# A change to a kernel

A Trainium2 kernel in raw Bass. Each change is traced through the code before it is run; then its result is given, and at the end why.

## The inputs

From the reference program:

~~~python
D_MODEL = 1024
BATCH = 1
SEQ = 512
DEPTH = 1
DEC_BATCH = 8
DEC_SEQ = 1
PAST_LEN = 2048
PAGE_SIZE = 128
N_META = 16
HA = 8
DK_A = 128
DV_A = 128
D_A = HA * DV_A
D_QKV_A = 3 * D_A
CONV_W = 4
CHUNK = 64
HB = 8
DH_B = 128
D_B = HB * DH_B
Q_BLOCK = 128
SB_SCALE = DH_B ** -0.5
D_FF = (((8 * D_MODEL + 2) // 3 + 255) // 256) * 256
D_IN = D_QKV_A + D_A + 2 * HA + 3 * D_B + 2 * D_MODEL
EPS = 1e-6
F32 = jnp.float32
kernel_name = 'hybrid_gdn_stickbreaking_decode_step'
_drawn_inputs = setup_inputs
def setup_inputs(seed: int = 0) -> dict:
    key = jax.random.key(seed)
    ks = jax.random.split(key, 24)
    n_pages = PAST_LEN // PAGE_SIZE
    n_phys = (DEC_BATCH * n_pages * 5 + 3) // 4
    def nrm(k, shape, s):
        return jax.random.normal(k, shape, F32) * s
    page_table = jax.random.permutation(ks[6], n_phys)[:DEC_BATCH * n_pages].reshape(
        DEC_BATCH, n_pages).astype(jnp.int32)
    return {
        'x_prompt': nrm(ks[0], (BATCH, SEQ, D_MODEL), 1.0),
        'x_sample': nrm(ks[1], (DEC_BATCH, DEC_SEQ, D_MODEL), 1.0),
        'cache_k': nrm(ks[2], (DEPTH, n_phys, PAGE_SIZE, HB, DH_B), 1.0),
        'cache_v': nrm(ks[3], (DEPTH, n_phys, PAGE_SIZE, HB, DH_B), 1.0),
        'state_rec': nrm(ks[4], (DEPTH, DEC_BATCH, HA, DK_A, DV_A), 0.1),
        'state_conv': nrm(ks[5], (DEPTH, DEC_BATCH, CONV_W - 1, D_QKV_A), 1.0),
        'page_table': page_table,
        'meta_tokens': nrm(ks[7], (N_META, D_MODEL), 1.0),
        'norm_mix': 1.0 + nrm(ks[8], (DEPTH, D_MODEL), 0.01),
        'w_in': nrm(ks[9], (DEPTH, D_MODEL, D_IN), D_MODEL ** -0.5),
        'conv_w': nrm(ks[10], (DEPTH, CONV_W, D_QKV_A), CONV_W ** -0.5),
        'a_log': jnp.log(jax.random.uniform(ks[11], (DEPTH, HA), F32, 1.0, 16.0)),
        'dt_bias': -4.0 + nrm(ks[12], (DEPTH, HA), 0.5),
        'gdn_norm': 1.0 + nrm(ks[13], (DEPTH, DV_A), 0.01),
        'sb_bias': -6.0 + nrm(ks[21], (DEPTH, HB), 0.5),
        'w_pa': nrm(ks[14], (DEPTH, D_A, D_MODEL), D_A ** -0.5),
        'w_pb': nrm(ks[15], (DEPTH, D_B, D_MODEL), D_B ** -0.5),
        'w_o': nrm(ks[16], (DEPTH, D_MODEL, D_MODEL), D_MODEL ** -0.5),
        'norm_ffn': 1.0 + nrm(ks[17], (DEPTH, D_MODEL), 0.01),
        'w_ffn_in': nrm(ks[18], (DEPTH, D_MODEL, 2 * D_FF), D_MODEL ** -0.5),
        'w_ffn_out': nrm(ks[19], (DEPTH, D_FF, D_MODEL), D_FF ** -0.5),
        'norm_final': 1.0 + nrm(ks[20], (D_MODEL,), 0.01),
    }
def setup_inputs(seed=0):
    import zlib
    import numpy as np
    out = dict(_drawn_inputs(seed))
    spreads = {}
    factors = {'norm_mix': 3.907, 'gdn_norm': 8.0, 'sb_bias': 8.0, 'norm_ffn': 8.0, 'norm_final': 5.915}
    for name, (base, spread) in spreads.items():
        noise = np.random.default_rng([zlib.crc32(name.encode()), seed]).standard_normal(out[name].shape)
        drawn = base * np.exp(spread * noise) if base else spread * noise
        out[name] = __import__('jax').numpy.asarray(drawn.astype(out[name].dtype))
    for name, factor in factors.items():
        out[name] = (out[name] * factor).astype(out[name].dtype)
    return out
~~~

## The kernel

This version passes the check below. Parts that the changes do not touch are left out, as marked.

~~~python
from contextlib import ExitStack
import concourse.bass as bass
from concourse import mybir
F32 = mybir.dt.float32
F32R = mybir.dt.float32r
I32 = mybir.dt.int32
ALU = mybir.AluOpType
ACT = mybir.ActivationFunctionType
AX = mybir.AxisListType
P = 128
D = 1024
KT = D // P
META, SEQ, DB = 16, 512, 8
LP = META + SEQ
TOKENS = LP + DB
# ... lines 16 to 18 left out
LAST = TOKENS - 4 * P
LASTP = LP - 4 * P
H = 8
PAGES, PAGE = 16, 128
CW = 4
D_FF = 2816
FT = D_FF // P
SCALE = float(P) ** -0.5
EPS = 1e-6
NQKV = 24
SEGS = 9
RING = 4
# ... lines 31 to 47 left out
T_AB, T_Q, T_SEG = 0, 1, 9
T_PB = T_SEG + SEGS * KT
T_O = T_PB + KT
# ... lines 51 to 57 stand in the diff
    if T_FI <= t < T_FO:
        return "act" if (t - T_FI) % 2 == 0 else "dve"
    return "act"
READ_COUNT = []
# ... lines 62 to 70 stand in the diff
             (1, 128, 528, 1, 0), (4, 512, 528, 1, 400),
# ... lines 72 to 74 left out
SB_ALL = 1344
def sb_at(kt, q):
# ... lines 77 to 96 stand in the diff
        K_ISSUE[_s, 2 * _q] = K_ISSUE.get((_s, 2 * _q), []) + _pages[_half:]
# ... lines 98 to 111 left out
QUAD_TILES = [41, 42, 43, 44, 44, 45, 45, 46, 46, 47] + [i for i in range(8 * 6, 8 * 8 + 7) if i != 8 * 7 + 3]
QUAD_AT = {}
for _n, _t in enumerate(QUAD_TILES):
# ... lines 115 to 126 left out
for _n in range(N_QUAD):
    _m = quad_before(_n)
    _t = 8 * 5 if _m is None else QUAD_TILES[_m] + 1
    QUAD_ISSUE.setdefault(max(_t, max(QUAD_ISSUE, default=0)), []).append(_n)
LAST_QUAD = {QUAD_TILES[n]: quad_of(n)[0] for n in range(QUADS - 1, N_QUAD, QUADS)}
SUM_V_AT = {t + 1: b for t, b in LAST_QUAD.items()}
def fr(v):
    return v.bitcast(F32R)
def build(nc, io):
    with ExitStack() as ctx:
# ... lines 137 to 142 left out
        def sem(name):
            return ctx.enter_context(nc.semaphore(name))
        ps = ctx.enter_context(nc.psum_tensor("ps", [P, 8, 512], F32))
        xn, xn2 = twins("xn", [P, KT, TOKENS])
        obT, obT2 = twins("obT", [P, H, TOKENS])
        wring, wring2 = twins("wring", [P, RING, KT * P])
        kring, kring2 = twins("kring", [P, RING, D])
        vring, vring2 = twins("vring", [P, RING, D])
        qv, qv2 = twins("qv", [P, 4, D])
        qbc, qbc2 = qv[:, 0:2, :], qv2[:, 0:2, :]
        vacc, vacc2 = qv[:, 2:4, :], qv2[:, 2:4, :]
        rows, rows2 = twins("rows", [P, D])
        qrow = rows[0:DB, :]
        dz = sb("dz", [P, 4, P])
        de = sb("de", [P, P])
        dsp = sb("dsp", [P, P])
        dsuf = sb("dsuf", [P, 2, P])
        dw = sb("dw", [P, DB, P])
        ident = sb("ident", [P, P])
        ones = sb("ones", [P, P])
# ... lines 163 to 176 left out
        abT = rows[32:32 + 2 * H, 0:TOKENS]
        R, R2 = twins("R", [P, 21056])
        def at(o, *shape):
            n = 1
            for s in shape:
                n *= s
            v = R[:, o:o + n]
            if len(shape) == 2:
                v = v.rearrange("p (a b) -> p a b", a=shape[0])
            return v
        A8 = KT * TOKENS
# ... lines 188 to 194 left out
        qbT = at(0, H, TOKENS)
# ... lines 196 to 205 left out
        cT = at(0, NQKV, TOKENS)
        oaT = at(0, H, TOKENS)
        G0 = 3 * A8
# ... lines 209 to 213 left out
        vrows = vring[:, :, :].rearrange("p a n -> p (a n)")
        knorm = [vrows[:, 512 * i:512 * i + 512] for i in range(4)]
# ... lines 216 to 222 stand in the diff
        Lm = {32: in_heads(kring, 2), 64: in_heads(kring, 3)}
        gm, QL, DC, O, osq = slot(6), slot(7), [in_heads(qbc, 0), slot(2)], in_heads(qbc, 1), slot(3)
        vnb, S = in_heads(vacc, 0), in_heads(vacc, 1)
        Tm = [in_heads(vring, 2), in_heads(vring, 0)]
        Um = [in_heads(vring, 3), in_heads(vring, 1)]
# ... lines 228 to 235 stand in the diff
        x4dram = nc.dram_tensor("x4dram", [H, 256], F32).ap()
        cvt = vacc[:, 1, 64:64 + NQKV * DB].rearrange("p (n b) -> p n b", b=DB)
# ... lines 238 to 240 left out
        obdram = nc.dram_tensor("obdram", [P, H, 512], F32).ap()
# ... lines 242 to 246 left out
        xs1, xs1_end = at(0, TT - 1, D), at(4 * A8 + 2 * TOKENS, D)
        gtmp = at(0, 2, TOKENS)
# ... lines 249 to 256 stand in the diff
        def cut(buf, n, o=0):
            return [buf[:, o + i * TOKENS:o + (i + 1) * TOKENS] for i in range(n)]
# ... lines 259 to 262 left out
        def kept_all(views):
            return [v[:, META:TOKENS] for v in views]
        m_full, x_full, h_full = (kept_all(v) for v in low_parts(obT, R, kring, qbc, vacc, lvl, rows))
        m_lo, x_lo, h_lo = (kept_all(v) for v in low_parts(obT2, R2, kring2, qbc2, vacc2, lvl2, rows2))
# ... lines 267 to 273 stand in the diff
        sq2, rstd2 = obT[:, 0:2, :], obT[:, 2, :]
        small = sb("small", [P, 11, 40])
        gt, bt, gP, eG, eR, eL, nbG, tmp1, tmp2, eal = (small[:, i, :] for i in range(10))
# ... lines 277 to 282 left out
        epsc = sb("epsc", [P, 1])
# ... lines 284 to 297 stand in the diff
        dve_read = sem("dve_read")
        k_used, v_used = sem("k_used"), sem("v_used")
        xt_ready, xt_a, xt_d = sem("xt_ready"), sem("xt_a"), sem("xt_d")
        sq_ready, sq_used = sem("sq_ready"), sem("sq_used")
        ms_ready, rt_ready, rc_ready, xn_ready = sem("ms_ready"), sem("rt_ready"), sem("rc_ready"), sem("xn_ready")
        par_t, par_c, cb_c = sem("par_t"), sem("par_c"), sem("cb_c")
        qr_t, qr_c, qd_out, qb_in = sem("qr_t"), sem("qr_c"), sem("qd_out"), [sem("qb_in0"), sem("qb_in1")]
# ... lines 305 to 312 left out
        s_msp, s_c, s_arg, s_marg, s_w, s_av, s_o = (sem(n) for n in ("s_msp", "s_c", "s_arg", "s_marg", "s_w", "s_av", "s_o"))
# ... lines 314 to 320 stand in the diff
        x_zero, x_st, x_ok, x_out, x4_out = sem("x_zero"), sem("x_st"), sem("x_ok"), sem("x_out"), sem("x4_out")
        tu_zero, u4_in = sem("tu_zero"), sem("u4_in")
        tu_in = [sem(f"tu_in{i}") for i in range(4)]
        n_sq, n_ss, n_act, n_dve, n_tt = (sem(n) for n in ("n_sq", "n_ss", "n_act", "n_dve", "n_tt"))
        nrow = rows[64:64 + H, 0:LP]
        co_t, co_c = sem("co_t"), sem("co_c")
        ab_t, ab_d, ab_a, ab_p, ab_row, ab_m = (sem(n) for n in ("ab_t", "ab_d", "ab_a", "ab_p", "ab_row", "ab_m"))
        g_pe, g_act, g_dve, g_pool = (sem(n) for n in ("g_pe", "g_act", "g_dve", "g_pool"))
# ... lines 329 to 335 stand in the diff
        a_full, a_hi, a_lo = sem("a_full"), sem("a_hi"), sem("a_lo")
        def slot_value(n):
            return 16 * (n // RING + 1)
        pieces = weight_pieces()
        def done(t):
            return piece_of(t) + (3 if t >= T_FO else 1)
        def wait_read(eng, t):
            eng.wait_ge(act_read if reader(t) == "act" else dve_read, READ_COUNT[t])
        def w_load(sp, p):
            name, col, k0, k1, n = pieces[p]
            if p >= RING:
                sp.wait_ge(w_used, p - RING + 1)
            dst = wring[:, p % RING, :].rearrange("p (k n) -> p k n", k=KT)[:, 0:k1 - k0, 0:n]
            src = io[name][k0 * P:k1 * P, col:col + n].rearrange("(k p) n -> p k n", p=P)
# ... lines 350 to 366 stand in the diff
            else:
                act.wait_ge(dve_read, READ_COUNT[T_FI + 2 * (i - 2 * KT) + 1])
            nc.scalar.activation(fr(dst), src, ACT.Copy).then_inc(a_hi, 1)
# ... lines 370 to 372 left out
        def gate_hi(dst, src):
            nc.scalar.activation(fr(dst), src, ACT.Copy).then_inc(g_hi, 1)
        def gate_lo(dve, i, hi, full, lo):
            dve.wait_ge(g_hi, i + 1)
            nc.vector.tensor_tensor(fr(lo), full, hi, ALU.subtract).then_inc(g_lo, 1)
        def sampled_columns(views):
            return [v[:, KEPT - DB:KEPT] for v in views]
        def w_block(p, k):
            return wring[:, p % RING, :].rearrange("p (k n) -> p k n", k=KT)[:, k, 0:pieces[p][4]]
# ... lines 382 to 435 left out
        def _(sp):
# ... lines 437 to 450 left out
            sp.dma_start(prow[3 * KT:3 * KT + 1, :], io["gdn_norm"]).then_inc(par_in, 16)
            sp.dma_start(crow[0:CW * NQKV, :], io["conv_w"]).then_inc(par_in, 16)
            sp.dma_start(alog[:, :], io["a_log"].to_broadcast([P, H])).then_inc(par_in, 16)
            sp.dma_start(dtb[:, :], io["dt_bias"].to_broadcast([P, H])).then_inc(par_in, 16)
            sp.dma_start(sbb[:, :], io["sb_bias"].to_broadcast([P, H])).then_inc(par_in, 16)
# ... lines 456 to 480 stand in the diff
                    sp.wait_ge(v_used, quad_before(n) + 1)
                ring = (vring, kring)[quad_ring(n)]
                for i in range(4):
                    row = page_row(b, 4 * g + i)
# ... lines 485 to 552 left out
            for s in range(SEGS):
                for j in range(KT):
                    t = s * KT + j
                    if 2 <= s < 5:
                        for b, p in K_ISSUE.get((s, j), []):
                            k_page(b, p)
                    if T_SEG + t + 3 < T_O:
                        w_load(sp, T_SEG + t + 3)
                    if t == 0:
# ... lines 562 to 575 stand in the diff
# ... lines 576 to 586 left out
                if s == 1:
                    for i in range(2 * H):
                        for b, p in K_PAGES["att", i]:
                            k_page(b, p)
                        if i == 0:
# ... lines 592 to 598 stand in the diff
# ... lines 599 to 622 left out
        def _(pe):
# ... lines 624 to 636 left out
            def square_sums(u):
                a = META if u else 0
                n = (TOKENS - a) // 2
                for k in range(KT):
                    pe.wait_ge(sq_ready, KT * u + k + 1)
                    sq_u = (sq, sq1, sq2)[u]
                    for i in range(2):
# ... lines 644 to 678 stand in the diff
                    last.then_inc(w_used, 1)
# ... lines 680 to 815 left out
            def q_columns():
                pe.wait_ge(n_act, 1)
                for t in range(TT):
                    n = chunk(t)
                    m = tr(ps[0:n, 7, 8 * t:8 * t + 8], nrow[:, t * P:t * P + n], ident[64:64 + H, 64:64 + H])
# ... lines 821 to 834 stand in the diff
                pe.wait_ge(ab_row, 32)
                mm(ps[:, 7, 384:512], ones[0:1, :], srow[0:1, :], start=True, stop=True).then_inc(ab_m, 1)
# ... lines 837 to 1013 left out
            tr(ps[:, 6, P:P + 96], crow[0:96, :], ident[0:96, 0:96]).then_inc(par_t, 1)
# ... lines 1015 to 1017 left out
            for n in range(NQKV):
# ... lines 1019 to 1045 stand in the diff
                        if s == 5:
# ... lines 1047 to 1053 left out
                        cumulate(SUMS_AT[s, j])
# ... lines 1055 to 1060 stand in the diff
                    if 2 <= u <= 5:
# ... lines 1062 to 1117 left out
        def _(act):
# ... lines 1119 to 1162 left out
            def attend():
# ... lines 1164 to 1180 left out
                for h in range(H):
                    act.wait_ge(s_marg, h + 1)
                    go(zs[h % 3], zs[h % 3], ACT.Exp).then_inc(s_w, 1)
# ... lines 1184 to 1190 stand in the diff
                go(y, y, ACT.Silu).then_inc(cs_done, 1)
# ... lines 1192 to 1214 left out
            def q_square(h):
# ... lines 1216 to 1218 left out
                go(qsq[h % 3], cT[:, h, 0:LP], ACT.Square).then_inc(n_sq, 1)
            def q_rows():
                act.wait_ge(n_ss, H)
                nc.scalar.copy(halves(nrow), ps[0:H, 6:8, 0:LP // 2]).then_inc(n_act, 1)
            def sampled_norm():
# ... lines 1224 to 1230 stand in the diff
                go(nr_s, ps[:, 5, 0:P], ACT.Sqrt, bias=epsc[:, :]).then_inc(n_act, 1)
                act.wait_ge(n_dve, 3)
                go(nr_t, nr_q, ACT.Sqrt, bias=epsc[:, :]).then_inc(n_act, 1)
            def decays():
                act.wait_ge(par_in, 16 * 8)
                go(eal[:, 0:H], alog[:, :], ACT.Exp).then_inc(ab_a, 1)
                act.wait_ge(ab_d, AB_X)
                go(tmp2, tmp1, ACT.Abs).then_inc(ab_a, 1)
                act.wait_ge(ab_a, 2)
                go(tmp2, tmp2, ACT.Exp, scale=-1.0).then_inc(ab_a, 1)
                act.wait_ge(ab_a, 3)
                go(tmp2, tmp2, ACT.Ln, bias=1.0).then_inc(ab_a, 1)
                go(bt.rearrange("p (t h) -> p t h", h=H), ab5[:, :, H:2 * H], ACT.Sigmoid).then_inc(ab_a, 1)
# ... lines 1244 to 1250 left out
            def chunks():
# ... lines 1252 to 1274 left out
                for c in range(TT):
# ... lines 1276 to 1284 left out
                    for g in G2:
                        after("pe", c, "vn", g)
                        nc.scalar.copy(vnb[0:n, 4 * g:4 * g + 4, :], wide(4 + g, c, P)).then_inc(g_act, 1)
                    if c + 1 < TT:
                        decay_columns(c + 1)
                    after("dve", c, "ms")
# ... lines 1291 to 1301 stand in the diff
                           ps[:, 6 + g, 0:4 * n].rearrange("p (h j) -> p h j", h=4), ACT.Copy,
# ... lines 1303 to 1313 left out
            act.wait_ge(eps_ready, 1)
            copy_x(0, hT0)
            def x_there(k):
# ... lines 1317 to 1338 stand in the diff
# ... lines 1339 to 1419 left out
                if s == 4:
# ... lines 1421 to 1427 stand in the diff
# ... lines 1428 to 1462 left out
        def _(dve):
# ... lines 1464 to 1469 left out
            def normalise(u, src, w0, rs):
# ... lines 1471 to 1478 left out
                for k in range(KT):
# ... lines 1480 to 1503 stand in the diff
                v.scalar_tensor_tensor(z, z, SCALE, sbb[:, :].unsqueeze(1).to_broadcast([P, PAGES, H]),
                                       ALU.mult, ALU.add).then_inc(dz_ready, 1)
# ... lines 1506 to 1639 left out
            def decays():
# ... lines 1641 to 1648 stand in the diff
            def log_decays():
                dve.wait_ge(ab_a, 4)
                dve.wait_ge(ab_d, 4)
                v.scalar_tensor_tensor(tmp1, tmp1, 0.0, tmp2, ALU.max, ALU.add).then_inc(ab_d, 1)
                dve.wait_ge(ab_d, 5)
                v.scalar_tensor_tensor(t5(gt), t5(tmp1), -1.0, eal[:, 0:H].unsqueeze(1).to_broadcast([P, TT, H]),
                                       ALU.mult, ALU.mult).then_inc(ab_d, 1)
            def chunks():
# ... lines 1657 to 1708 left out
                for c in range(TT):
# ... lines 1710 to 1754 left out
                    v.tensor_tensor(O[0:n, :, :], O[0:n, :, :], per_head(onr[0:n, 2 * H:3 * H], P), ALU.mult)\
# ... lines 1756 to 1766 stand in the diff
# ... lines 1767 to 1771 left out
# ... lines 1772 to 1778 stand in the diff
                split_lo(dve, z + 1)
# ... lines 1780 to 1811 left out
            dve.wait_ge(par_t, 1)
            v.tensor_copy(cols[:, 0:25], ps[:, 6, 0:25]).then_inc(par_c, 1)
            v.tensor_copy(convw[:, :, :], ps[:, 6, P:P + 96].rearrange("p (i n) -> p i n", i=CW)).then_inc(par_c, 1)
# ... lines 1815 to 1840 stand in the diff
                        decay_products(0)
                        decay_products(1)
                    if (s, q) == (4, 0):
# ... lines 1844 to 1852 stand in the diff
# ... lines 1853 to 1941 left out
        def _(pool):
# ... lines 1943 to 1990 left out
            def decay_rows(c, dst):
                n = chunk(c)
                return g_.tensor_tensor(dst[0:n, :, 0:n], tri_gt[0:n, 0:n].unsqueeze(1).to_broadcast([n, H, n]),
                                        per_head(gP[0:n, H * c:H * c + H], n), ALU.mult)
# ... lines 1995 to 2010 left out
            for c in (0, 1):
                decay_rows(c, gms[c]).then_inc(gm_ok, 1)
            for n in range(NQKV):
# ... lines 2014 to 2020 stand in the diff
# ... lines 2021 to 2124 left out
    arrays, io = {}, {}
# ... lines 2126 to 2128 left out
        io[name] = nc.dram_tensor(f"in_{name}", shape, mybir.dt.from_np(a.dtype), kind="ExternalInput").ap()
    io["state_conv3"] = io["state_conv"].rearrange("(b i) n -> b i n", i=3)
    for name, shape, _ in _OUTS:
        io[name] = nc.dram_tensor(f"out_{name}", shape, F32, kind="ExternalOutput").ap()
# ... lines 2133 to 2135 left out
~~~

## The check

Each version is built for the chip and then run in the instruction-level simulator with its race detector on. The run must end, and the outputs must be finite and agree with the reference within bounds. A version can fail by a data race, a semaphore race, a deadlock, NaN or inf, wrong values, a read of memory that it has not written, or a refusal by the build. The simulator fills memory that was never written with NaN and refuses most reads of bytes that still belong to an earlier tile.

## Change 1, to the kernel above

~~~diff
--- before.py
+++ after.py
@@ -51,7 +51,7 @@
 T_FI = T_O + KT
 T_FO = T_FI + 2 * FT
 TILES = T_FO + KT
-FIRST_SPLIT = T_SEG + 5 * KT
+T_Z = T_SEG + 5 * KT
 def reader(t):
     if T_SEG + 8 * KT <= t < T_FI or t >= T_FO:
         return "dve"
@@ -62,9 +62,22 @@
 for _t in range(TILES):
     READ_COUNT.append(sum(reader(u) == reader(_t) for u in range(_t + 1)))
 def first_token(t):
-    return 0 if t == T_AB or T_SEG <= t < T_SEG + 5 * KT else META
+    return 0 if t == T_AB or T_SEG <= t < T_Z else META
 def half_of(t):
     return (TOKENS - first_token(t)) // 2
+def high_slot(p):
+    if p <= 12 or 45 <= p < T_Z:
+        return "va", (p % 2 if p <= 12 else (p - 45) % 2)
+    if p < T_Z:
+        return (("vr", 2), ("vr", 3), ("va", 0), ("va", 1))[(p - 13) % 4]
+    return ("qb", p % 2) if p < T_O else ("vr", p % RING)
+def high_before(p):
+    return max((m for m in range(max(p - RING, 0), p) if high_slot(m) == high_slot(p)), default=None)
+def split_lead(t):
+    return 2 if 11 <= t <= 42 else 1
+SPLIT_AT = {}
+for _p in range(2, T_Z):
+    SPLIT_AT.setdefault(min(t for t in range(T_Z) if t + split_lead(t) >= _p), []).append(_p)
 def piece_of(t):
     return t if t < T_FO else T_FO + 3 * (t - T_FO)
 SB_PIECES = [(0, META, LP, 0, 0),
@@ -77,20 +90,29 @@
     for k, a, b, bank, col in SB_PIECES:
         if k == kt and a <= q < b:
             return bank, col + q - a, SB_FLAT[bank] + col + q - a
-K_PLAN = [((0, q), 8) for q in range(4)] + [((1, q), 4) for q in range(4)]
-K_PLAN += [(("att", i), 3 - i % 2) for i in range(2 * H)]
-K_PLAN += [((2, q), 5) for q in range(4)] + list(zip([(3, q) for q in range(4)], (4, 4, 3, 3)))
-K_PLAN += list(zip([(4, q) for q in range(4)], (3, 2, 1, 0)))
+K_PLAN = list(zip([(0, q) for q in range(4)], (4, 5, 5, 4))) + [((1, q), 4) for q in range(4)]
+K_PLAN += [(("att", i), 3 - (i % 4 == 3)) for i in range(2 * H)]
+K_PLAN += list(zip([(2, q) for q in range(4)], (2, 5, 5, 5))) + list(zip([(3, q) for q in range(4)], (4, 3, 3, 3)))
+K_PLAN += list(zip([(4, q) for q in range(4)], (2, 1, 1, 0)))
 K_PAGES = {}
-_n = 0
+_n = PAGES
 for _key, _count in K_PLAN:
     K_PAGES[_key] = [(m // PAGES, m % PAGES) for m in range(_n, _n + _count)]
     _n += _count
+K_LATE = PAGES + sum(_count for _key, _count in K_PLAN if _key[0] in (0, 1, "att"))
+def k_slot(n):
+    if n < PAGES:
+        return n
+    return (n - PAGES) % 6 if n < K_LATE else (n - K_LATE) % RING
+def k_use(n):
+    return sum(k_slot(m) == k_slot(n) for m in range(PAGES, n + 1))
+def k_before(n):
+    return max((m for m in range(n) if k_slot(m) == k_slot(n)), default=None)
 K_ISSUE = {}
 for (_s, _q), _pages in K_PAGES.items():
     if _s in (0, 1):
-        _half = (len(_pages) + 1) // 2
-        K_ISSUE[_s, 2 * _q], K_ISSUE[_s, 2 * _q + 1] = _pages[:_half], _pages[_half:]
+        _half, _t = (len(_pages) + 1) // 2, KT * _s + 2 * _q - 2
+        K_ISSUE[_t // KT, _t % KT], K_ISSUE[_t // KT, _t % KT + 1] = _pages[:_half], _pages[_half:]
     elif _s != "att":
         _half, _t = (len(_pages) + 1) // 2, max(KT * 2, KT * _s + 2 * _q - 1)
         K_ISSUE[_t // KT, _t % KT] = K_ISSUE.get((_t // KT, _t % KT), []) + _pages[:_half]
@@ -216,7 +238,7 @@
         lsmall = lvl[:, 0:5, :].rearrange("p a n -> p (a n)")
         DR = [slot(2 + c) for c in range(4)] + [lsmall[:, 0:P].rearrange("p (h j) -> p h j", h=H)]
         gms = [slot(6), slot(7)]
-        PA, X, XT, xtmp = vring[:, 0, :], vring[:, 1, :], vring[:, 0, :], at(G0 + 7 * 1024, 1024)
+        PA, X, XT, xtmp = vring[:, 0, :], vring[:, 1, :], vring[:, 0, :], at(G0 + 7 * 1024 + 32, 992)
         PA4, X4 = lsmall[0:H, 128:384], lsmall[0:H, 384:640]
         ksq = lsmall[:, 128:256]
         krs, bvs = [slot(0), slot(1)], [in_heads(kring, 0), in_heads(kring, 1)]
@@ -228,8 +250,13 @@
         U4 = lsmall[:, 0:P].rearrange("p (h j) -> p h j", h=H)
         vflat = vring[:, 2:4, :].rearrange("p a n -> p (a n)")
         ztmp = vacc[:, 1, :].rearrange("p (a t) -> p a t", a=2)
-        vhalf = qv[:, 2:4, :].rearrange("p a n -> p (a n)")[:, SB_ALL:SB_ALL + 512]
-        qsq = [vacc[:, :, :].rearrange("p a n -> p (a n)")[:, LP * i:LP * i + LP] for i in range(3)]
+        qsq = [at(G0 + 6 * 1024, LP), at(G0 + 6 * 1024 + LP, LP), at(G0 + 1080, LP)]
+        sqs = vacc[:, 0, 0:P]
+        early = [kring[:, i, :] for i in range(RING)] + [vring[:, i, :] for i in range(RING)]
+        early += [at(14344 + 1024 * i, 1024) for i in range(6)] + [at(9408 + 1024 * i, 1024) for i in range(2)]
+        def k_view(n):
+            return early[n] if n < PAGES else early[k_slot(n)]
+        diag = [de, dsp]
         adram = nc.dram_tensor("adram", [P, 1024], F32).ap()
         xdram = [nc.dram_tensor(f"xdram{i}", [P, 1024], F32).ap() for i in range(2)]
         a4dram = nc.dram_tensor("a4dram", [H, 256], F32).ap()
@@ -249,8 +276,14 @@
         sq1 = at(3 * A8 + TT * D, 2, TOKENS)
         rstd1 = at(3 * A8 + TT * D + 2 * TOKENS, TOKENS)
         ytok = at(2 * A8, TT, D)
-        def w_high(p, n):
-            return qbc2[:, p % 2, 0:n] if p < T_O else vring2[:, p % RING, 0:n]
+        def w_high(p):
+            kind, i = high_slot(p)
+            return {"va": vacc2, "qb": qbc2, "vr": vring2}[kind][:, i, :]
+        def w_part(v, p):
+            n = (pieces[p][3] - pieces[p][2]) * P
+            if pieces[p][4] < P:
+                return v.rearrange("p (k n) -> p k n", k=KT)[:, :, 0:pieces[p][4]]
+            return v[:, 0:n]
         wlo = wring2
         def flat(buf):
             return buf[:, :, :].rearrange("p a n -> p (a n)")
@@ -267,7 +300,7 @@
         m_hi = kept_all(cut(flat(kring2), 7) + cut(flat(qbc2), 1))
         x_hi = kept_all(cut(flat(xn2), KT))
         h_hi = kept_all(cut(R2, FT, 2 * A8))
-        n_full, n_hi, n_lo = (kept_all(cut(flat(b), KT)) for b in (xn, obT2, xn2))
+        n_full, n_hi, n_lo = (cut(flat(b), KT) for b in (xn, obT2, xn2))
         oa_full, oa_lo = kept_all(cut(R, KT)), kept_all(cut(R2, KT))
         oa_hi = [R2[:, 4 * A8 + KEPT * i:4 * A8 + KEPT * i + KEPT] for i in range(7)] + [flat(lvl2)[:, 0:KEPT]]
         ob_full, ob_hi, ob_lo = kept_all(cut(R, KT, A8)), kept_all(cut(flat(obT2), KT)), kept_all(cut(R2, KT, A8))
@@ -284,14 +317,15 @@
         pick = sb("pick", [P, 2 * H - 1])
         ab5 = sb("ab5", [P, TT, 2 * H])
         convrow_sb = cT[:, 2 * H:2 * H + 6, 0:512]
-        g_dve0, eps_ready, kpad, pick_ready = sem("g_dve0"), sem("eps_ready"), sem("kpad"), sem("pick_ready")
+        eps_ready, pick_ready = sem("eps_ready"), sem("pick_ready")
         def convrows(a, b):
             return convrow_sb[a:b, :, :]
         const_step, const_ready, selv_ready = sem("const_step"), sem("const_ready"), sem("selv_ready")
         x_in = [sem("x_in0"), sem("x_in1")]
         par_in, pt_in, cst_in = sem("par_in"), sem("pt_in"), sem("cst_in")
         w_in_slot = [sem(f"w_in_slot{i}") for i in range(RING)]
-        k_in = [sem(f"k_in{i}") for i in range(RING)]
+        k_in = [sem(f"k_in{i}") for i in range(6)]
+        k_first, q_diag, q_mm, q_row = sem("k_first"), sem("q_diag"), sem("q_mm"), sem("q_row")
         v_in = [[sem(f"v_in{r}_{i}") for i in range(RING)] for r in range(2)]
         w_used = sem("w_used")
         act_read = sem("act_read")
@@ -314,7 +348,6 @@
         cv_first = sem("cv_first")
         up_zero, cv_step, cs_done, raw_c = sem("up_zero"), sem("cv_step"), sem("cs_done"), sem("raw_c")
         sc_step = sem("sc_step")
-        n_bg = sem("n_bg")
         gm_ok, dr_mm, dr_ex, dr_ok = sem("gm_ok"), sem("dr_mm"), sem("dr_ex"), sem("dr_ok")
         kn_sq, kn_ss, kn_ln, kn_rt, kn_ok = (sem(n) for n in ("kn_sq", "kn_ss", "kn_ln", "kn_rt", "kn_ok"))
         kk_mm, a_ok, a_out, a_in = sem("kk_mm"), sem("a_ok"), sem("a_out"), sem("a_in")
@@ -329,7 +362,6 @@
         t_in = [sem(f"t_in{i}") for i in range(4)]
         t_pe, t_dve, t_act, t_pool = (sem(n) for n in ("t_pe", "t_dve", "t_act", "t_pool"))
         z_done, zs_done = sem("z_done"), sem("zs_done")
-        zs_cp = sem("zs_cp")
         zsv = lsmall[:, 560:560 + H * DB].rearrange("p (h b) -> p h b", h=H)
         g_hi, g_lo, ob_out, ob_in = sem("g_hi"), sem("g_lo"), sem("ob_out"), sem("ob_in")
         w_hi, w_lo = sem("w_hi"), sem("w_lo")
@@ -350,17 +382,15 @@
             sp.dma_start(dst, src).then_inc(w_in_slot[p % RING], 16)
         def split_hi(act, t):
             for p in range(piece_of(t), done(t)):
-                n = (pieces[p][3] - pieces[p][2]) * P
                 act.wait_ge(w_in_slot[p % RING], slot_value(p))
-                if FIRST_SPLIT + 2 <= p < T_O:
-                    act.wait_ge(w_used, p - 1)
-                nc.scalar.activation(fr(w_high(p, n)), wring[:, p % RING, 0:n], ACT.Copy).then_inc(w_hi, 1)
+                if high_before(p) is not None:
+                    act.wait_ge(w_used, high_before(p) + 1)
+                nc.scalar.activation(fr(w_part(w_high(p), p)), w_part(wring[:, p % RING, :], p), ACT.Copy).then_inc(w_hi, 1)
         def split_lo(dve, t):
             for p in range(piece_of(t), done(t)):
-                n = (pieces[p][3] - pieces[p][2]) * P
-                dve.wait_ge(w_hi, p - FIRST_SPLIT + 1)
-                nc.vector.tensor_tensor(fr(wlo[:, p % RING, 0:n]), wring[:, p % RING, 0:n], w_high(p, n),
-                                        ALU.subtract).then_inc(w_lo, 1)
+                dve.wait_ge(w_hi, p + 1)
+                nc.vector.tensor_tensor(fr(w_part(wlo[:, p % RING, :], p)), w_part(wring[:, p % RING, :], p),
+                                        w_part(w_high(p), p), ALU.subtract).then_inc(w_lo, 1)
         def act_hi(act, i, dst, src):
             if i < 2 * KT:
                 act.wait_ge(a_full, i + 1)
@@ -456,25 +486,33 @@
             sp.dma_start(ptab[:, :], io["page_table"]).then_inc(pt_in, 16)
             sp.dma_start(cst[0:3 * DB, :], io["state_conv"]).then_inc(cst_in, 16)
             sp.dma_start(io["conv_sample"][:, 0:2, :], io["state_conv3"][:, 1:3, :]).then_inc(c_out, 16)
-            for p in range(T_SEG + 3):
+            for p in range(RING):
                 w_load(sp, p)
             sp.wait_ge(pt_in, 16)
             def page_row(b, p):
                 return sp.value_load(ptab[0:1, b * PAGES + p:b * PAGES + p + 1], min_val=0, max_val=NPHYS - 1)
+            def page_into(dst, b, p):
+                return sp.dma_start(dst.unsqueeze(1), io["cache_k"][bass.ds(page_row(b, p), 1), :, :]
+                                    .rearrange("a p n -> p a n"))
             def k_page(b, p):
                 n = b * PAGES + p
-                if n >= RING:
-                    sp.wait_ge(k_used, n - RING + 1)
-                row = page_row(b, p)
-                sp.dma_start(kring[:, n % RING:n % RING + 1, :],
-                             io["cache_k"][bass.ds(row, 1), :, :].rearrange("a p n -> p a n"))\
-                  .then_inc(k_in[n % RING], 16)
+                sp.wait_ge(k_used, k_before(n) + 1)
+                page_into(k_view(n), b, p).then_inc(k_in[k_slot(n)], 16)
                 if p == 6 and b + 1 < DB:
                     spread_q(b + 1)
             def spread_q(b):
                 if b >= 2:
                     sp.wait_ge(k_used, PAGES * (b - 1))
                 sp.dma_start(qbc[:, b % 2, :], qdram[b:b + 1, :].to_broadcast([P, D])).then_inc(qb_in[b % 2], 16)
+            for p in range(PAGES):
+                if p == PAGES - 2:
+                    sp.wait_ge(par_t, 2)
+                page_into(k_view(p), 0, p).then_inc(k_first, 16)
+            for p in range(RING, T_SEG + 3):
+                w_load(sp, p)
+            for i in range(2):
+                for b, p in K_ISSUE[-1, KT - 2 + i]:
+                    k_page(b, p)
             def v_quad(n):
                 b, g = quad_of(n)
                 if quad_before(n) is not None:
@@ -562,14 +600,14 @@
                         sp.wait_ge(qr_c, 1)
                         sp.dma_start(qdram[:, :], qrow[:, :]).then_inc(qd_out, 16)
                         sp.wait_ge(qd_out, 16)
-                        spread_q(0)
+                        spread_q(1)
                         decay_dma()
                     if s == 6 and j == 0:
                         for i in range(4):
                             store_states(i)
                         sp.dma_start(obR[:, :, META:LP], obdram[:, :, :]).then_inc(ob_in, 16)
                     if s < 2:
-                        for b, p in K_ISSUE[s, j]:
+                        for b, p in K_ISSUE.get((s, j), []):
                             k_page(b, p)
                     for n in QUAD_ISSUE.get(t, ()):
                         v_quad(n)
@@ -592,7 +630,7 @@
                             store_kv()
                 if s == 1:
                     sp.wait_ge(s_o, H)
-                    sp.dma_start(obdram[:, :, :], obT[:, :, META:LP]).then_inc(ob_out, 16)
+                    sp.dma_start(obdram[:, :, :], qbT[:, :, META:LP]).then_inc(ob_out, 16)
                 if s == 4:
                     get_inverse(1)
                     get_inverse(2)
@@ -644,35 +682,20 @@
                         m = mm(ps[:, 4 + i, 0:n], ones[:, :], sq_u[:, k % 2, a + i * n:a + i * n + n],
                                start=(k == 0), stop=(k == KT - 1))
                     m.then_inc(sq_used, 1)
-            def tile(t, src, ready=False):
-                if t >= 2:
-                    wait_read(pe, t - 2)
-                m, k, n_k = pieces[piece_of(t)][4], 0, FT if t >= T_FO else KT
-                a, n = first_token(t), half_of(t)
-                for p in range(piece_of(t), done(t)):
-                    pe.wait_ge(w_in_slot[p % RING], slot_value(p))
-                    for kk in range(pieces[p][3] - pieces[p][2]):
-                        if ready:
-                            pe.wait_ge(xn_ready, kk + 1)
-                        for i in range(2):
-                            last = mm(ps[0:m, 2 * (t % 2) + i, 0:n], w_block(p, kk),
-                                      src[:, k, a + i * n:a + i * n + n], start=(k == 0), stop=(k == n_k - 1))
-                        k += 1
-                    last.then_inc(w_used, 1)
-            def tile_split(t, hi, lo, ready=None):
+            def tile_split(t, hi, lo, ready=None, a=0, arrived=None):
                 if t >= 2:
                     wait_read(pe, t - 2)
                 k, n_k = 0, FT if t >= T_FO else KT
-                n = half_of(t)
+                n, m = half_of(t), pieces[piece_of(t)][4]
                 for p in range(piece_of(t), done(t)):
-                    pe.wait_ge(w_lo, p - FIRST_SPLIT + 1)
+                    pe.wait_ge(w_lo, p + 1)
                     for kk in range(pieces[p][3] - pieces[p][2]):
-                        w_h, w_l = w_high(p, KT * P)[:, kk * P:kk * P + P], wlo[:, p % RING, kk * P:kk * P + P]
+                        w_h, w_l = w_high(p)[:, kk * P:kk * P + m], wlo[:, p % RING, kk * P:kk * P + m]
                         if ready is not None:
-                            pe.wait_ge(a_lo, ready + k + 1)
+                            pe.wait_ge(arrived or a_lo, ready + k + 1)
                         for w, x in ((w_h, hi), (w_h, lo), (w_l, hi)):
                             for i in range(2):
-                                last = mm(ps[:, 2 * (t % 2) + i, 0:n], fr(w), fr(x[k][:, i * n:i * n + n]),
+                                last = mm(ps[0:m, 2 * (t % 2) + i, 0:n], fr(w), fr(x[k][:, a + i * n:a + i * n + n]),
                                           start=(k == 0 and w is w_h and x is hi),
                                           stop=(k == n_k - 1 and w is w_l))
                         k += 1
@@ -821,14 +844,17 @@
                 m.then_inc(n_tt, 1)
             def sampled_norm():
                 pe.wait_ge(n_sq, H + 1)
-                mm(ps[:, 5, 0:P], ones[:, :], qsq[1][:, 0:P], start=True, stop=True).then_inc(n_tt, 1)
+                mm(ps[:, 5, 0:P], ones[:, :], sqs, start=True, stop=True).then_inc(n_tt, 1)
             def decay_rows():
+                pe.wait_ge(act_read, READ_COUNT[T_AB])
+                pe.wait_ge(ms_ready, 1)
                 for t in range(TT):
                     n = rows_of(t)
-                    m = tr(ps[0:n, 7, 16 * t:16 * t + 16], abT[:, t * P:t * P + n], ident[32:48, 32:48])
+                    m = tr(ps[0:n, 5, 16 * t:16 * t + 16], abT[:, t * P:t * P + n], ident[32:48, 32:48])
                 m.then_inc(ab_t, 1)
             def decays():
                 pe.wait_ge(ab_p, 2)
+                pe.wait_ge(qr_c, 1)
                 mm(ps[:, 7, 128:168], tri_le[:, :], gP, start=True, stop=True)
                 mm(ps[:, 7, 192:232], tri_gt[:, :], gP, start=True, stop=True)
                 mm(ps[:, 7, 256:296], ones[:, :], gP, start=True, stop=True)
@@ -1019,27 +1045,31 @@
                 m = tr(ps[:, 6 + n // 12, 24 * (n % 12):24 * (n % 12) + 24], cst[0:24, n * P:n * P + P],
                        ident[0:24, 0:24])
             m.then_inc(par_t, 1)
+            def spread_head(h):
+                pe.wait_ge(q_diag, h + 1)
+                if h >= 2:
+                    pe.wait_ge(q_row, h - 1)
+                mm(ps[:, 6 + h % 2, 0:P], ones[:, :], diag[h % 2][:, :], start=True, stop=True).then_inc(q_mm, 1)
+            def query_rows():
+                pe.wait_ge(q_row, H)
+                for h in range(H):
+                    m = tr(ps[0:DB, 6 + h // 4, (h % 4) * P:(h % 4) * P + P], qbT[:, h, LP:TOKENS], ident[:, :])
+                m.then_inc(qr_t, 1)
             for t in range(T_SEG):
-                tile(t, xn, t == 0)
-            wait_read(pe, T_SEG - 1)
-            pe.wait_ge(cb_c, 2)
-            for h in range(H):
-                m = tr(ps[0:DB, 6 + h // 4, (h % 4) * P:(h % 4) * P + P], qbT[:, h, LP:TOKENS], ident[:, :])
-            m.then_inc(qr_t, 1)
-            pe.wait_ge(qr_c, 1)
-            decay_rows()
+                tile_split(t, n_hi, n_lo, None if t else 0, first_token(t), g_lo)
+                if t == 2:
+                    decay_rows()
+                    pe.wait_ge(cb_c, 2)
+                if t >= 2:
+                    spread_head(t - 2)
             for s in range(SEGS):
-                if s == 5:
-                    pe.wait_ge(g_lo, KT)
                 if s == 8:
                     pe.wait_ge(g_lo, 2 * KT)
                 if s == 6:
                     pe.wait_ge(t_dve, T_S0 + 16)
                 for j in range(KT):
-                    if s < 5:
-                        tile(T_SEG + s * KT + j, xn)
-                    elif s < 8:
-                        tile_split(T_SEG + s * KT + j, n_hi, n_lo)
+                    if s < 8:
+                        tile_split(T_SEG + s * KT + j, n_hi, n_lo, a=first_token(T_SEG + s * KT + j))
                     else:
                         tile_split(T_SEG + s * KT + j, oa_hi, oa_lo)
                     if s * KT + j in SUM_V_AT:
@@ -1055,6 +1085,10 @@
                     if s * KT + j in QUAD_AT:
                         for n in QUAD_AT[s * KT + j]:
                             v_quad(n)
+                    if (s, j) == (0, 0):
+                        spread_head(H - 1)
+                    if (s, j) == (0, 1):
+                        query_rows()
                     if (s, j) == (0, 4):
                         decays()
                     u = (s - 2) * KT + j
@@ -1184,7 +1218,7 @@
                     if h + 2 < H:
                         first(h + 2)
                     act.wait_ge(s_av, h + 1)
-                    nc.scalar.copy(obT[:, h, META:LP], ps[:, 6, :]).then_inc(s_o, 1)
+                    nc.scalar.copy(qbT[:, h, META:LP], ps[:, 6, :]).then_inc(s_o, 1)
             def silu_conv(n):
                 act.wait_ge(cv_step, (CW - 1) * (n + 1))
                 y = cT[:, CONV_ORDER[n], 0:LP]
@@ -1224,7 +1258,7 @@
                 act.wait_ge(sc_step, 7)
                 go(cT[:, :, LP:TOKENS], cT[:, :, LP:TOKENS], ACT.Silu).then_inc(cs_done, 1)
                 act.wait_ge(cs_done, NQKV + 1)
-                go(qsq[1][:, 0:P].rearrange("p (h b) -> p h b", b=DB), cT[:, 0:2 * H, LP:TOKENS], ACT.Square)\
+                go(sqs.rearrange("p (h b) -> p h b", b=DB), cT[:, 0:2 * H, LP:TOKENS], ACT.Square)\
                     .then_inc(n_sq, 1)
             def norm_roots():
                 act.wait_ge(n_tt, 2)
@@ -1291,11 +1325,6 @@
                     go(onr[0:n, H:2 * H], onr[0:n, 0:H], ACT.Sqrt, bias=epsc[0:n, :]).then_inc(g_act, 1)
                     if c + 1 < TT:
                         levels(c + 1)
-                    if 1 <= c <= 3:
-                        if c == 1:
-                            act.wait_ge(ob_out, 16)
-                        for k in range(3 * c - 3, min(3 * c, KT)):
-                            gate_hi(n_hi[k], n_full[k])
                     for g in G2:
                         after("pe", c, "ot", g)
                         go(oaT[:, 4 * g:4 * g + 4, t0:t0 + n],
@@ -1317,22 +1346,48 @@
                 act.wait_ge(xt_a, k + 1)
                 act.wait_ge(xt_d, k + 1)
             squares(0, hT0, sq, x_there, 0)
+            split_hi(act, 0)
+            split_hi(act, 1)
             root(0, rstd)
+            for k in range(KT):
+                act.wait_ge(xn_ready, k + 1)
+                gate_hi(n_hi[k], n_full[k])
+            def splits(t):
+                for p in SPLIT_AT.get(t, ()):
+                    split_hi(act, p)
+            def row_of(h):
+                act.wait_ge(q_mm, h + 1)
+                nc.scalar.copy(qbc[:, 0, h * P:h * P + P], ps[:, 6 + h % 2, 0:P]).then_inc(q_row, 1)
+            splits(T_AB)
             read_tile(T_AB, abT[:, :], m=2 * H)
             for n in range(KT):
+                splits(T_Q + n)
                 read_tile(T_Q + n, qbT[:, n, :])
-            decays()
+                if n >= 2:
+                    row_of(n - 2)
+                if n == 4:
+                    decays()
             for s in range(SEGS):
                 for j in range(KT):
                     t, n = T_SEG + s * KT + j, (s - 2) * KT + j
                     if (s, j) == (0, 5):
                         exp_decays()
+                    if t == 13:
+                        act.wait_ge(k_used, PAGES)
+                    if s == 2 and j == 5:
+                        act.wait_ge(k_used, K_LATE)
+                    if s == 3 and j == 0:
+                        act.wait_ge(ob_out, 16)
+                    if s < 5:
+                        splits(t)
                     if (s, j) in SOFT_AT:
                         softplus_part(SOFT_AT[s, j])
                     if (s, j) in WEIGHT_AT:
                         weights(WEIGHT_AT[s, j])
                     if s in (0, 1):
                         read_tile(t, (kbT, vbT)[s][:, j, :])
+                        if s == 0 and j < 2:
+                            row_of(H - 2 + j)
                     elif s in (2, 3, 4):
                         if n == 0:
                             act.wait_ge(v_out, 16 * 6)
@@ -1421,7 +1476,7 @@
                     silu_conv(NQKV - 2)
                     silu_conv(NQKV - 1)
                     chunks()
-                    split_hi(act, FIRST_SPLIT)
+                    split_hi(act, T_Z)
             act.wait_ge(v_used, N_QUAD)
             act.wait_ge(ob_s, DB - V_EARLY)
             nc.scalar.activation(fr(obT2[:, :, LP:TOKENS]), obR[:, :, LP:TOKENS], ACT.Copy).then_inc(g_hi, 1)
@@ -1480,24 +1535,36 @@
                     dst, full = (x_full[k], a_full) if u == 1 else (xn[:, k, :], xn_ready)
                     v.scalar_tensor_tensor(dst if u == 1 else dst[:, a:TOKENS], src[:, k, a:TOKENS], cols[:, w0 + k:w0 + k + 1], rs,
                                            ALU.mult, ALU.mult).then_inc(full, 1)
+                    if u == 0 and k >= 1:
+                        gate_lo(dve, k - 1, n_hi[k - 1], n_full[k - 1], n_lo[k - 1])
                     if u == 1 and k >= 1:
                         act_lo(dve, KT + k - 1, x_hi[k - 1], x_full[k - 1], x_lo[k - 1])
+                if u == 0:
+                    gate_lo(dve, KT - 1, n_hi[KT - 1], n_full[KT - 1], n_lo[KT - 1])
                 if u == 1:
                     act_lo(dve, 2 * KT - 1, x_hi[KT - 1], x_full[KT - 1], x_lo[KT - 1])
             def k_page(b, p):
                 n = b * PAGES + p
-                dve.wait_ge(k_in[n % RING], slot_value(n))
+                dve.wait_ge(k_in[k_slot(n)], 16 * k_use(n))
                 if p == 0:
-                    dve.wait_ge(qb_in[b % 2], 16 * (b // 2 + 1))
+                    dve.wait_ge(qb_in[b % 2], 16 * ((b + 1) // 2))
                     if b >= 4:
                         dve.wait_ge(d_w, b - 3)
                 for h in range(H):
-                    kh = kring[:, n % RING, h * P:h * P + P]
+                    kh = k_view(n)[:, h * P:h * P + P]
                     m = v.tensor_tensor_reduce(kh, kh, qbc[:, b % 2, h * P:h * P + P], 1.0, 0.0, ALU.mult,
                                                ALU.add, dz[:, b % 4, p * H + h:p * H + h + 1])
                 m.then_inc(k_used, 1)
                 if p == PAGES - 1:
                     scale_scores(b)
+            def first_head(h):
+                dve.wait_ge(q_row, h + 1)
+                for p in range(PAGES):
+                    kh = k_view(p)[:, h * P:h * P + P]
+                    m = v.tensor_tensor_reduce(kh, kh, qbc[:, 0, h * P:h * P + P], 1.0, 0.0, ALU.mult,
+                                               ALU.add, dz[:, 0, p * H + h:p * H + h + 1])
+                    if h == H - 1:
+                        m.then_inc(k_used, 1)
             def scale_scores(b):
                 dve.wait_ge(k_used, PAGES * (b + 1))
                 z = dz[:, b % 4, :].rearrange("p (a h) -> p a h", h=H)
@@ -1641,8 +1708,8 @@
                 v.memset(ab5[:, :, :], 0.0).then_inc(ab_d, 1)
                 dve.wait_ge(ab_d, 1)
                 dve.wait_ge(ab_t, 1)
-                v.tensor_copy(ab5[:, 0:4, :], ps[:, 7, 0:64].rearrange("p (t h) -> p t h", t=4)).then_inc(ab_d, 1)
-                v.tensor_copy(ab5[0:LAST, 4, :], ps[0:LAST, 7, 64:80]).then_inc(ab_d, 1)
+                v.tensor_copy(ab5[:, 0:4, :], ps[:, 5, 0:64].rearrange("p (t h) -> p t h", t=4)).then_inc(ab_d, 1)
+                v.tensor_copy(ab5[0:LAST, 4, :], ps[0:LAST, 5, 64:80]).then_inc(ab_d, 1)
                 dve.wait_ge(ab_d, 3)
                 v.tensor_tensor(t5(tmp1), ab5[:, :, 0:H], dtb[:, :].unsqueeze(1).to_broadcast([P, TT, H]), ALU.add)\
                     .then_inc(ab_d, 1)
@@ -1756,11 +1823,6 @@
                         .then_inc(g_dve, 1)
                     if c + 1 < TT:
                         levels(c + 1)
-                    if 1 <= c <= 3:
-                        if c == 1:
-                            dve.wait_ge(w_used, done(T_SEG + 5 * KT - 1))
-                        for k in range(3 * c - 3, min(3 * c, KT)):
-                            gate_lo(dve, k, n_hi[k], n_full[k], n_lo[k])
             def sampled_delta():
                 count = [0]
                 def step(ins):
@@ -1772,7 +1834,7 @@
                 def of(i):
                     return cT[:, H * i:H * i + H, LP:TOKENS].rearrange("p h b -> p b h")
                 qk, kk, t1, vn, t2, o, osq, rs, eg, be = (dsm[:, i, :] for i in range(10))
-                z = FIRST_SPLIT
+                z = T_Z
                 split_lo(dve, z)
                 step(v.tensor_tensor(bh(qk), of(0), of(1), ALU.mult))
                 step(v.tensor_copy(bh(kk), of(1)))
@@ -1815,26 +1877,53 @@
             dve.wait_ge(par_c, 2)
             dve.wait_ge(xt_a, KT)
             dve.wait_ge(xt_d, KT)
+            split_lo(dve, 0)
+            split_lo(dve, 1)
             normalise(0, hT0, 0, rstd)
             dve.wait_ge(par_t, 2)
             for i in range(2):
                 v.tensor_copy(cbuf[:, 12 * i:12 * i + 12, :],
                               ps[:, 6 + i, 0:288].rearrange("p (n c) -> p n c", n=12)).then_inc(cb_c, 1)
             dve.wait_ge(xn_ready, KT)
-            v.memset(R[:, 2 * A8:2 * A8 + P], 0.0).then_inc(kpad, 1)
+            v.memset(R[:, 2 * A8:2 * A8 + P], 0.0)
+            def splits(t):
+                for p in SPLIT_AT.get(t, ()):
+                    split_lo(dve, p)
+            def diagonal(h):
+                dve.wait_ge(act_read, READ_COUNT[T_Q + h])
+                if h >= 2:
+                    dve.wait_ge(q_mm, h - 1)
+                v.tensor_scalar(diag[h % 2][:, :], ident[:, :], qbT[:, h, LP:LP + 1], None, ALU.mult).then_inc(q_diag, 1)
+            splits(T_AB)
+            for h in range(H):
+                splits(T_Q + h)
+                diagonal(h)
+                if h == 0:
+                    dve.wait_ge(k_first, 16 * PAGES)
+                if h >= 1:
+                    first_head(h - 1)
+                if h == 2:
+                    decays()
+                if h == 5:
+                    log_decays()
+            splits(T_SEG)
+            first_head(H - 1)
+            scale_scores(0)
+            splits(T_SEG + 1)
             dve.wait_ge(qr_t, 1)
             v.tensor_copy(qrow[:, :].rearrange("p (a n) -> p a n", a=2), ps[0:DB, 6:8, :]).then_inc(qr_c, 1)
-            decays()
-            log_decays()
             for s in range(5):
                 if s == 1:
                     dve.wait_ge(ab_a, 8)
-                    v.scalar_tensor_tensor(nbG, bt, -1.0, eG, ALU.mult, ALU.mult).then_inc(n_bg, 1)
+                    v.scalar_tensor_tensor(nbG, bt, -1.0, eG, ALU.mult, ALU.mult)
                 if s == 2:
                     dve.wait_ge(qd_out, 16)
                     v.memset(nr_q, 0.0).then_inc(n_dve, 1)
                     v.memset(upad[:, :, 0:CW - 1], 0.0).then_inc(up_zero, 1)
                 for q in range(4):
+                    t0 = T_SEG + s * KT + 2 * q
+                    if (s, q) != (0, 0):
+                        splits(t0)
                     if (s, q) in SP_AT:
                         chain_sp(SP_AT[s, q])
                     if (s, q) == (3, 3):
@@ -1844,9 +1933,16 @@
                         decay_products(4)
                     if s in (2, 3, 4) and (s - 2) * KT + 2 * q >= 2:
                         conv((s - 2) * KT + 2 * q - 2)
+                        if s < 4:
+                            splits(t0 + 1)
                         conv((s - 2) * KT + 2 * q - 1)
-                    for b, p in K_PAGES.get((s, q), []):
+                    pages = K_PAGES.get((s, q), [])
+                    for i, (b, p) in enumerate(pages):
+                        if i == 2 and s < 2 and (s, q) != (0, 0):
+                            splits(t0 + 1)
                         k_page(b, p)
+                    if (s, q) == (2, 0) or s == 4:
+                        splits(t0 + 1)
                     if (s, q) == (3, 3):
                         decay_products(2)
                         decay_products(3)
@@ -2014,7 +2110,8 @@
                 pool.wait_ge(act_read, READ_COUNT[T_SEG + 2 * KT + n])
                 g_.tensor_copy(rawt[:, CONV_ORDER[n], :], upad[:, n % 2, CW - 1 + LP - 3:CW - 1 + TOKENS])\
                     .then_inc(raw_c, 1)
-                if n == 1:
+                if n == 22:
+                    pool.wait_ge(w_used, done(T_SEG + 2 * KT + 18))
                     zero_inverse(0)
                 if 3 <= n <= 6:
                     decay_mask(n - 3)
~~~

### Trace

1. Hunks in order.
- Constants: `T_Z` = 49, `high_slot`, `high_before`, `SPLIT_AT`, over `vacc`, `vring` and `qbc`.
- `K_PLAN`, `k_slot`, `k_before`, `k_use`: batch 0's 16 pages get own places, then 6 slots, then 4.
- Views: `xtmp`, `qsq`, `sqs`, `early`, `diag`, `w_high`, `w_part`. `n_full/hi/lo` become full width.
- Semaphores: `g_dve0`, `kpad`, `n_bg`, `zs_cp` go. `k_first`, `q_diag`, `q_mm`, `q_row` come, and `k_in` has 6.
- Splits: every weight is now split. SP: first pages, `spread_q(1)`, `obdram` from `qbT`.
- PE: `tile` goes, `spread_head` and `query_rows` come, `decay_rows` moves to bank 5.
- ACT: early gates and splits, `row_of`, attention output to `qbT`, new waits. DVE: gates, `diagonal`, `first_head`, splits. Pool: `zero_inverse(0)` at n = 22.

2. Page totals. Segments 0 and 1 give 18 + 16, and attention gives 48 - 4 = 44. So `K_LATE` = 16 + 78 = 94. Segments 2, 3 and 4 give 17 + 13 + 4 = 34, for a total of 128 = 8 * 16. Slots: n = 16 is slot 0 with `k_before` = 0. n = 22 is slot 0, before = 16. n = 94 is slot 0, before = 88, so it waits `k_used` 89. n = 98 has before = 94. `k_use` counts per slot from 16, matching `k_in[k_slot(n)]`. `k_first` is awaited only at its full 256. The counts hold.

3. Query broadcast counts. `spread_q(1)` fills `qb_in[1]` first, and `16 * ((b + 1) // 2)` is 16 for b = 1, 16 for b = 2, 32 for b = 3. `spread_q(2)` waits `k_used` 16, the end of batch 0's use of `qbc[:, 0]`. Closed.

4. Start-up cycle of ACT, PE and DVE. At h, DVE splits p = h + 2, makes diagonal h (needs tile h + 1 read), then `first_head(h - 1)` needs `q_row` h. ACT gives that after reading tile h + 2, whose weight DVE split just before. ACT first splits h + 3 and waits for `w_used` h + 2, tile h + 1. PE runs `spread_head(h - 1)` after tile h + 1, with diagonal h - 1 made. For h = 0, 4 and 7 no cycle appears. ACT `decays()` at n = 4 needs DVE's at h = 2, which needs `q_row` 2 from n = 3. `log_decays` at h = 5 follows `ab_a` 4. Closed.

5. Broadcast value. `ones` times the diagonal of `qbT[:, h, LP]` gives q[n] on every partition. Column LP is decode batch 0. `diag` reuse waits `q_mm` h - 1, and banks 6/7 reuse waits `q_row` h - 1, with `cb_c` 2 before the first. `query_rows` waits `q_row` 8, and `decays` on bank 7 waits `qr_c`. Closed.

6. Do the high parts overwrite live pages? `vring` and `vring2` must share bytes: R alone is 84,224 bytes, and doubling the buffers does not fit in 208 KiB. `early[6]` is `vring[:, 2]`. p = 13 goes to ("vr", 2), and `SPLIT_AT` places it at t = 11 because 11 + 2 = 13. Yet `act.wait_ge(k_used, PAGES)` stands at t == 13, and `high_before(13)` is None. DVE's `first_head(7)` could still be using page 6.

7. The remaining wait in that split is `w_in_slot` for weight 13. SP issues it with `w_load(sp, T_SEG + t + 3)` at t = 1, after `sp.wait_ge(qr_c, 1)` at t = 0. DVE raises `qr_c` after `first_head(H - 1)` and after `scale_scores(0)`, which waits `k_used` 16. So weight 13 cannot arrive before all pages are used. p = 14 is later still. The chain closes step 6.

8. Does this `qr_c` wait make a cycle? DVE first splits p = 10 and 11. Weight 11 loads in the prologue at `w_used` 8. ACT splits 11 at t = 10 after `w_used` 10, tile 9. PE reaches `query_rows` after tile 10, whose weight is split at t = 9. `row_of(7)` follows ACT's read of tile 10. No cycle. SP's prologue pages 16 to 19 wait `k_used` 1 to 4, raised at `first_head(7)`, which needs only weights up to 11.

9. High slot reuse outside the window. p = 16 uses va 1, last held by 11, outside `range(12, 16)`. `w_load(16)` waits `w_used` 13, which covers tile 11. p = 45 finds 43 and p = 46 finds 44. p = 49 and 89 change kind. Closed.

10. Do all splits appear on DVE? Segments 0 and 1: `i == 2` is reached with 4 or 5 pages. (2, 0) has its own clause, the rest of 2 and 3 splits between convs, and 4 after its pages. At (2, 0) page 95 is issued at t = 17 after `w_load(29)`, which waits tile 25, already split. At (2, 1) `w_load(30)` waits tile 26, and page 98 waits `k_used` 95. Both are reachable; tile 27's read needs conv(0), done before `splits(28)`. No cycle.

11. Attention around tile 24: p = 25 and 26 are already split into vr 2 and 3, while pages use `vring` 0 and 1. p = 27, the next va part, is split by ACT at t = 25. Attention scratch in `vacc` is therefore clear of it.

12. `qbT` as output: head h is written after `s_av`, when its scores are consumed. Its DMA must precede conv writes to `cT`, same bytes. ACT waits `ob_out` at (3, 0), and a conv of segment 3 waits for ACT's read. Segment 2 depends on `CONV_ORDER`, which is left out.

13. Gates: `gate_lo` rewrites `xn` only after `g_hi`, and PE waits `g_lo` k + 1 on tile 0. Columns: a = 0, n = 268 or a = 16, n = 260, inside 536. T_AB uses m = 16 with row step P in both parts. `g_lo` counts remain 8 then 16.

14. Other moves. `decay_rows` in bank 5 waits `ms_ready` and the tile 0 read. `sqs` in `vacc` follows the sampled conv, which uses `cvt` and follows the last tile reads. Removed `kpad` and `n_bg` increments are followed by later DVE increments on the same queue. `zero_inverse(0)` waits `w_used` 44, past p = 42, the last in vr. The first two `qsq` buffers span G0 + 6144 to G0 + 7200, and `xtmp` begins at G0 + 7200. The users of these slots (`gms`) and the owners of R under `early` are partly left out.

15. No printed line yields a fault. The riskiest access is weight 13's high part into `vring` slot 2 while batch 0's page 6 sits there. It is closed by `sp.wait_ge(qr_c, 1)` ahead of `w_load(13)`. The residual risk is a race in R, where `qsq`, `gms` and the early pages meet. The forecast is a pass.

Verdict before the run: it passes the check (chance of passing: 72 in 100).

### Result

The version deadlocked.

~~~text
DeadlockException: Deadlock detected!
simulate(): machine quiescent with 29 timeline(s) still parked — deadlock:
  core 0 I-15076: parked on SemWait { wait: SyncWait { sync_type: semaphore, id: 112, ant_name: Some("w_in_slot2"), wait_mode: sem_ge_imm, wait_value: Some(128), wait_reg: None }, receive_overhead_ns: 4 }
  core 0 I-1664: parked on SemWait { wait: SyncWait { sync_type: semaphore, id: 135, ant_name: Some("k_used"), wait_mode: sem_ge_imm, wait_value: Some(97), wait_reg: None }, receive_overhead_ns: 0 }
  core 0 I-17506: parked on SemWait { wait: SyncWait { sync_type: semaphore, id: 249, ant_name: Some("w_hi"), wait_mode: sem_ge_imm, wait_value: Some(31), wait_reg: None }, receive_overhead_ns: 7 }
  core 0 I-19524: parked on SemWait { wait: SyncWait { sync_type: semaphore, id: 133, ant_name: Some("act_read"), wait_mode: sem_ge_imm, wait_value: Some(29), wait_reg: None }, receive_overhead_ns: 35 }
[cut]
~~~

## Trying a fix

The cut message shows ACT parked on `w_in_slot2` >= 128, weight 30, in `splits(28)`; DVE on `w_hi` >= 31, the same weight; SP on `k_used` >= 97. `act_read` 29 means tile 28, which ACT cannot read. The second K_PLAN segment gives (2, 1) pages 96 to 100, and SP issues 99 and 100 at (2, 2) before `w_load(30)`. `k_before(100)` is 96, but DVE's new `splits(t0 + 1)` waits for weight 30 before page 96. The cycle closes. Pages 105 (waiting for 101 before weight 32) and 110 (106, weight 34) repeat it. Weight loads must precede such pages. Reordering SP cures all three; moving DVE's split would delay its overlap with the convolutions.

~~~diff
--- before.py
+++ after.py
@@ -592,9 +592,9 @@
                 for j in range(KT):
                     t = s * KT + j
+                    if T_SEG + t + 3 < T_O:
+                        w_load(sp, T_SEG + t + 3)
                     if 2 <= s < 5:
                         for b, p in K_ISSUE.get((s, j), []):
                             k_page(b, p)
-                    if T_SEG + t + 3 < T_O:
-                        w_load(sp, T_SEG + t + 3)
                     if t == 0:
                         sp.wait_ge(qr_c, 1)
~~~

At each even step 2q of segment 2, SP now loads weight 28 + 2q before the pages that wait within their own group. The first half, issued earlier, waits only for older groups. The load itself waits for tile 24 + 2q, which DVE's second convolution already needs before its pages, so no reverse cycle appears. No count or space changes. The remaining risk is a later fault hidden so far, such as `zero_inverse(0)` or bytes shared in R. Chance of passing: 72 in 100.

The patched version passed the check.

The run confirms the cure: each weight load now stands ahead of the pages of its step. The patched version was not run on a chip. Given up: in segments 2 to 4 pages queue behind a load's `w_used` wait. No run tested the repeats at pages 105 and 110 alone. "The second K_PLAN segment" is segment 2; at (2, 0) no `conv` runs, so the forecast's reason starts at q = 1. The body of `conv` is left out, so the tile that it waits for, on which that reason rests, is not shown.

## Why change 1 failed

The rule, from the code: no SP instruction may wait for DVE work that follows a wait on a later SP load. Before the change, tiles ahead of segment 5 used `tile`, so DVE split none of their weights. The Trainium skill, "Debugging Trainium Hangs", lists unsatisfiable semaphore waits as a cause of hangs. The cycle holds whatever the timing, so a chip would hang too (not run).

The trace in hindsight. Step 10 went wrong. It looked at this exact place and wrote "At (2, 1) `w_load(30)` waits tile 26, and page 98 waits `k_used` 95. Both are reachable". It stopped at page 98 and never took pages 99 and 100.

The step also said page 95 "is issued at t = 17 after `w_load(29)`". Both halves are false. With a count of 2, both halves of (2, 0) land on (2, 0), so page 95 goes at t = 16, ahead even of `w_load(28)`.

Its last clause followed the DVE order only as far as `splits(28)`, without asking which weight that splits. Listing SP's queue for t = 16 to 18 beside DVE's (2, 1) would have shown the cycle. Step 15's "No printed line yields a fault" is false for the same reason. The page totals and slots of step 2 recount correctly.

To carry over. When a change makes a consumer engine wait for weights further ahead, write out the loading queue's exact order of ring loads beside the consumer's order. Check every page up to the last one of the group, because each ring-reuse wait ahead of a load can close a cycle.
